# A change to a kernel

A Trainium2 kernel in Tile. Each change is traced through the code before it is run; then its result is given, and at the end why.

## The inputs

From the reference program:

~~~python
D_MODEL = 1024
BATCH = 1
SEQ = 512
DEPTH = 2
CHUNK = 64
N_MIXERS = 2
POOL_WINDOWS = (2, 4, 8, 16)
POOL_GROUPS = len(POOL_WINDOWS)
POOL_GW = D_MODEL // POOL_GROUPS
N_HEADS = 16
HEAD_DIM = D_MODEL // N_HEADS
LEFT_CHUNKS = 8
BAND_CHUNKS = LEFT_CHUNKS + 1
BAND = BAND_CHUNKS * CHUNK
REL_CLIP = 256
D_FF = 2816
CONV_W = 3
N_A = (DEPTH + 1) // 2
N_B = DEPTH // 2
EPS = 1e-6
kernel_name = "hybrid_pool_chunkattn_convffn"
_drawn_inputs = setup_inputs
def setup_inputs(seed: int = 0) -> dict:
    key = jax.random.key(seed)
    ks = jax.random.split(key, 16)
    f32 = jnp.float32
    D, F = D_MODEL, D_FF
    nrm = lambda k, shape, s: jax.random.normal(k, shape, f32) * s
    return {
        "x": nrm(ks[0], (BATCH, SEQ, D), 1.0),
        "mix_norm": 1.0 + nrm(ks[1], (DEPTH, D), 0.02),
        "ffn_norm": 1.0 + nrm(ks[2], (DEPTH, D), 0.02),
        "pool_w": nrm(ks[3], (N_A, POOL_GROUPS, POOL_GW, POOL_GW), POOL_GW ** -0.5),
        "pool_b": nrm(ks[4], (N_A, D), 0.02),
        "pool_scale": 1.0 + nrm(ks[5], (N_A, D), 0.1),
        "attn_wqkv": nrm(ks[6], (N_B, D, 3 * D), D ** -0.5),
        "attn_q_norm": 1.0 + nrm(ks[7], (N_B, HEAD_DIM), 0.02),
        "attn_k_norm": 1.0 + nrm(ks[8], (N_B, HEAD_DIM), 0.02),
        "attn_rel_bias": nrm(ks[9], (N_B, N_HEADS, 2 * REL_CLIP + 1), 0.1),
        "attn_wo": nrm(ks[10], (N_B, D, D), D ** -0.5),
        "ffn_w_gate": nrm(ks[11], (DEPTH, D, F), D ** -0.5),
        "ffn_w_val": nrm(ks[12], (DEPTH, D, F), D ** -0.5),
        "ffn_conv_w": nrm(ks[13], (DEPTH, CONV_W, F), CONV_W ** -0.5),
        "ffn_conv_b": nrm(ks[14], (DEPTH, F), 0.02),
        "ffn_w_out": nrm(ks[15], (DEPTH, F, D), F ** -0.5),
    }
def setup_inputs(seed=0):
    import zlib
    import numpy as np
    out = dict(_drawn_inputs(seed))
    spreads = {}
    factors = {'mix_norm': 3.529,
     'ffn_norm': 3.197,
     'pool_b': 2.811,
     'attn_q_norm': 8.0,
     'attn_k_norm': 8.0,
     'attn_rel_bias': 6.862,
     'ffn_conv_b': 4.829}
    for name, (base, spread) in spreads.items():
        noise = np.random.default_rng([zlib.crc32(name.encode()), seed]).standard_normal(out[name].shape)
        drawn = base * np.exp(spread * noise) if base else spread * noise
        out[name] = __import__('jax').numpy.asarray(drawn.astype(out[name].dtype))
    for name, factor in factors.items():
        out[name] = (out[name] * factor).astype(out[name].dtype)
    return out
~~~

## The kernel

This version passes the check below. Parts that the changes do not touch are left out, as marked.

~~~python
from contextlib import ExitStack, nullcontext
import concourse.bass as bass
import concourse.tile as tile
from concourse import mybir
from concourse._compat import with_exitstack
from concourse.masks import make_identity
F32 = mybir.dt.float32
F32R = mybir.dt.float32r
AF = mybir.ActivationFunctionType
OP = mybir.AluOpType
PSUM = bass.MemoryType.PSUM
P = 128
S = 512
D = 1024
KD = D // P
F = 2816
NF = F // P
H = 16
HD = 64
NPAIR = H // 2
TT = S // P
WINDOWS = (2, 4, 8, 16)
PADW = 16
BANDW = P + PADW
EPS = 1e-6
CLIP = 256
RLEN = 639
NEG = -1e30
HALF = S // 2
LINE, CONST = 512, 128
# ... lines 31 to 39 stand in the diff
PLACES = ("o.x1 q.c5 f.s2 o.x2 f.s3 o.x3 f.b11", "f.a1 f.h2 f.s4 o.l4 q.c6 n.load o.b22", "o.a3 f.h3 f.l2 o.a4 f.b21", "o.c0 f.a2 f.l3 f.a5 o.t4",
          "n.h1 f.h4 o.c1 o.v3 o.c2 o.v4 f.t2", "f.v1 o.c3 n.l1 f.v2 f.t3", "n.s1 o.c4 f.t1")
OUT = ((0, 5), (5, 6), (11, 6), (17, 5))
GM = 6
WAIT, HOLD = (0, 2, 4, 4), 3
C_MIXN = (0, 8)
C_FFNN = (16, 24)
C_PB, C_PS = 32, 40
C_CW = (48, 48 + 4 * NF)
C_QN = 48 + 8 * NF
C_KN = C_QN + 1
NCOL = C_KN + 1
@with_exitstack
def trunk(ctx: ExitStack, tc: tile.TileContext, xt, xT, cols, band, edge, poolw, gv, wout, wqk, wv, wo, rel, out):
    nc = tc.nc
    consts = ctx.enter_context(tc.tile_pool(name="consts", bufs=1))
    wp = ctx.enter_context(tc.tile_pool(name="wp", bufs=3))
    act = ctx.enter_context(tc.tile_pool(name="act", bufs=1))
    tmp = ctx.enter_context(tc.tile_pool(name="tmp", bufs=1))
    dram = ctx.enter_context(tc.tile_pool(name="dram", bufs=1, space=bass.MemoryType.DRAM))
    ps = ctx.enter_context(tc.tile_pool(name="ps", bufs=1, space=PSUM))
    X = [act.tile([P, S], F32, name=f"X{k}") for k in range(KD)]
    set1 = [act.tile([P, S], F32R, name=f"one{k}") for k in range(2 * KD)]
    two = [act.tile([P, 2 * S], F32R, name=f"two{k}") for k in range(KD)]
    set2 = [two[k // 2][:, k % 2 * S:(k % 2 + 1) * S] for k in range(2 * KD)]
    def psum(tag, name, bufs=2):
        return ps.tile([P, S], F32, name=name, tag=tag, bufs=bufs)
    tmp.tile([P, 32], F32, name="fill1")
    def g_tile(name):
        return tmp.tile([P, S], F32, name=name, tag="g", bufs=6)
    def split(raw, hi, lo, eng=None, eng_hi=None):
        if eng_hi:
            eng_hi.tensor_copy(hi, raw)
        else:
            nc.scalar.activation(hi, raw, AF.Copy)
        return (eng or nc.vector).tensor_sub(lo, raw, hi.bitcast(F32))
    def split_scaled(src, scale, hi, lo):
        nc.scalar.activation(hi, src, AF.Copy, scale=scale)
        nc.vector.scalar_tensor_tensor(lo, src, scale, hi.bitcast(F32), op0=OP.mult, op1=OP.subtract)
    def load_split(src, n, name, pool=None, eng=None, tag=(None, None), eng_hi=None):
        raw = wp.tile([P, 1024], F32, name=f"{name}_r", tag="wr")
        if pool:
            hi, lo = (pool.tile([P, n], F32R, name=f"{name}_{c}", tag=t, bufs=2 if t == "as" else 1) for c, t in zip("hl", tag))
        else:
            hi, lo = (wp.tile([P, 1024], F32R, name=f"{name}_{c}", tag=f"w{c}", bufs=2) for c in "hl")
        nc.sync.dma_start(raw[:, :n] if len(src.shape) == 2 else raw.rearrange("p (a b) -> p a b", a=src.shape[1]), src)
        split(raw[:, :n], hi[:, :n], lo[:, :n], eng, eng_hi)
        return hi, lo
    def mm3(o, sh, sl, mh, ml, first, last, **how):
        yield nc.tensor.matmul(o, sh, mh, start=first, stop=False, **how)
        yield nc.tensor.matmul(o, sh, ml, start=False, stop=False, **how)
        yield nc.tensor.matmul(o, sl, mh, start=False, stop=last, **how)
    def run(steps):
        step = None
        for step in steps:
            pass
        return step
    def rsqrt(a, y, t):
        nc.scalar.activation(t, a, AF.Ln)
        seed = nc.scalar.activation(y, t, AF.Exp, scale=-0.5)
        nc.vector.scalar_tensor_tensor(t, y, -0.5, y, op0=OP.mult, op1=OP.mult)
        nc.vector.tensor_mul(t, t, a)
        return seed, nc.vector.scalar_tensor_tensor(y, t, 1.5, y, op0=OP.add, op1=OP.mult)
    def small(name, n, tag="nw"):
        return tmp.tile([P, n], F32, name=name, tag=f"{tag}{n}", bufs=4)
    def sumsq(k, acc, name):
        sq = g_tile(f"{name}_sq{k}") if k else acc
        nc.scalar.activation(sq, X[k], AF.Square)
        if k:
            nc.gpsimd.tensor_add(acc, acc, sq)
    def frame_rstd(acc, name, then=None):
# ... lines 111 to 113 left out
        a, y, t_ = (small(f"{name}_{c}", TT) for c in "ayt")
        nc.vector.tensor_scalar(a, st[:, :TT], 1.0 / D, EPS, op0=OP.mult, op1=OP.add)
        if then:
            then()
        return y, *rsqrt(a, y, t_)
    def on_all(y, name, then=None):
        rb = psum("S", f"{name}_rb", 4)
        for t in range(TT):
            nc.tensor.transpose(rb[:, t * P:(t + 1) * P], y[:, t:t + 1].to_broadcast([P, P]), ident)
# ... lines 123 to 129 left out
    def mixer(sp):
        nc.scalar.preload_act_table_set("natural_log_exp_and_others")
        XT = [sp.tile([P, D], F32, name=f"xt{t}") for t in range(TT)]
# ... lines 133 to 135 left out
        rs = sp.tile([H, RLEN], F32, name="rs")
# ... lines 137 to 144 left out
        raws = [wp.tile([P, 1024], F32, name=f"gv0_0_{i}_r", tag="wr") for i in range(2)]
        for i in range(2):
            nc.sync.dma_start(raws[i], gv[0, 0, i])
        for k in range(KD):
            nc.sync.dma_start(X[k], xT[:, k, :])
# ... lines 150 to 163 left out
        a, y, t_ = (small(f"n0_{c}", TT) for c in "ayt")
        junk = [sp.tile([P, D], mybir.dt.bfloat16, name=f"junk{t}") for t in range(TT)]
        def squares(t, on_act, c=slice(0, D), at=None):
            o = ss[:, t:t + 1] if at is None else ss[:, at:at + 1]
            if on_act:
                nc.scalar.activation(junk[t][:, c], XT[t][:, c], AF.Square, scale=D ** -0.5, accum_out=o)
            else:
                nc.vector.tensor_tensor_reduce(out=junk[t][:, c], in0=XT[t][:, c], in1=XT[t][:, c], scale=1.0 / D, scalar=0.0,
                                               op0=OP.mult, op1=OP.add, accum_out=o)
        def hi(t, c=slice(0, D)):
            nc.scalar.activation(two[t][:, c], XT[t][:, c], AF.Copy, scale=y[:, t:t + 1])
        def lo(t):
            nc.vector.scalar_tensor_tensor(two[TT + t], XT[t], y[:, t:t + 1], two[t].bitcast(F32), op0=OP.mult, op1=OP.subtract)
        def eps(c):
            nc.vector.tensor_scalar(a[:, c], ss[:, c], EPS, None, op0=OP.add)
# ... lines 179 to 181 left out
        nc.vector.scalar_tensor_tensor(a[:, 0:1], ss[:, 0:1], EPS, ss[:, TT:TT + 1], op0=OP.add, op1=OP.add)
        nc.vector.tensor_copy(bd0[:, :, :BANDW], bd)
        rsqrt(a[:, 0:1], y[:, 0:1], t_[:, 0:1])
        nc.scalar.activation(bdr[:, :, P:P + BANDW], bd, AF.Copy)
# ... lines 186 to 193 left out
        rsqrt(a[:, 1:2], y[:, 1:2], t_[:, 1:2])
# ... lines 195 to 199 left out
        rsqrt(a[:, 2:TT], y[:, 2:TT], t_[:, 2:TT])
        pw = [sp.tile([P, 4 * S], F32R, name=f"pw{c}") for c in "hl"]
        zs = [slice(z * 1024, (z + 1) * 1024) for z in range(2)]
        nc.scalar.activation(pw[0][:, zs[0]], pwr[:, zs[0]], AF.Copy)
# ... lines 204 to 209 left out
        nc.scalar.activation(pw[0][:, zs[1]], pwr[:, zs[1]], AF.Copy)
        bs = consts.tile([P, KD], F32, name="bs")
        nc.vector.tensor_mul(bs, col[:, C_PB:C_PB + KD], col[:, C_PS:C_PS + KD])
        for k in range(4):
            nc.gpsimd.tensor_add(X[k], X[k], bs[:, k:k + 1].to_broadcast([P, S]))
        def bias(k):
            nc.scalar.activation(X[k], X[k], AF.Identity, bias=bs[:, k:k + 1])
# ... lines 217 to 244 left out
        def square(k):
            if k:
                sq.append(g_tile(f"f0_sq{k}"))
            nc.scalar.activation(sq[k], X[k], AF.Square)
            if 0 < k < 4:
                nc.gpsimd.tensor_add(acc, acc, sq[k])
        def parts_of(k):
            split_scaled(X[k], col[:, C_FFNN[0] + k:C_FFNN[0] + k + 1], set1[k], set1[KD + k])
        second = [(two[2 + 4 * i], two[3 + 4 * i]) for i in range(2)]
        for k in range(KD):
# ... lines 255 to 257 left out
            for c in range(2):
                s = slice(j * P, (j + 1) * P)
                run(mm3(o_, hi[:, c, s], lo[:, c, s], set1[2 * g + c], set1[KD + 2 * g + c], c == 0, c == 1))
            nc.vector.scalar_tensor_tensor(X[k], o_, col[:, C_PS + k:C_PS + k + 1], X[k], op0=OP.mult, op1=OP.add)
            if k in (1, 2):
                split(raws[k - 1], *first[k - 1])
# ... lines 264 to 267 left out
            if k == KD - 1:
                nc.scalar.activation(second[0][0], XT[0], AF.Copy)
# ... lines 270 to 273 left out
        nc.scalar.activation(second[1][0], XT[1], AF.Copy)
# ... lines 275 to 279 left out
        nc.gpsimd.tensor_scalar(rs[:, :384], rs[:, :384], -1.0, None, op0=OP.mult)
        nc.gpsimd.tensor_copy(rs[:, 384:], rs[:, 383:384].to_broadcast([H, RLEN - 384]))
        nc.gpsimd.dma_start(rdram, rs)
        nc.gpsimd.tensor_scalar(gq[:, 0:1], col[:, C_QN:C_QN + 1], -0.125, None, op0=OP.mult)
# ... lines 284 to 290 left out
    rdram = dram.tile([H, RLEN], F32, name="rdram")
    ET = mybir.EngineType
    with tc.tile_pool(name="start", bufs=1) as sp, tc.manual_schedule(engines={ET.PE, ET.DVE, ET.Activation, ET.Pool, ET.SP}):
        first, second, acc0 = mixer(sp)
    def prepare(XS, c, name):
        acc = g_tile(f"{name}_acc")
        for k in range(KD):
            split_scaled(X[k], col[:, c + k:c + k + 1], XS[k], XS[KD + k])
# ... lines 299 to 301 left out
    def ffn(l, first, pool, acc, summed=None):
# ... lines 303 to 316 left out
        def parts(raw, n, name, out_=False, later=False):
            if out_:
                hi, lo = (out_tile(f"{name}_{c}", c) for c in "hl")
            elif next(ring) == "w":
                hi, lo = (wp.tile([P, 1024], F32R, name=f"{name}_{c}", tag=f"w{c}", bufs=2) for c in "hl")
            else:
                hi, lo = (pool.tile([P, 1024], F32R, name=f"{name}_{c}", tag=f"b{c}", bufs=1) for c in "hl")
            if later:
                nc.scalar.activation(hi[:, :n], raw[:, :n], AF.Copy)
                return hi, lo, lambda: nc.vector.tensor_sub(lo[:, :n], raw[:, :n], hi[:, :n].bitcast(F32))
            split(raw[:, :n], hi[:, :n], lo[:, :n])
            return hi, lo
        def weights(f, i):
            return parts(raw_tile(f"gv{l}_{f}_{i}", gv[l, f, i]), 1024, f"gv{l}_{f}_{i}")
        def hidden(f, a, finish):
# ... lines 332 to 335 left out
            for j in range(1, 3):
                nc.vector.scalar_tensor_tensor(c[:, j:], a[:, :S - j], cw[2 - j], c[:, j:], op0=OP.mult, op1=OP.add)
# ... lines 338 to 345 left out
            nc.scalar.activation(slot[f][0], c, AF.Copy)
            yield
            nc.vector.tensor_sub(slot[f][1], c, slot[f][0].bitcast(F32))
        def early():
            o, w, at = {}, {}, 0
            n = KIND.count("u")
            units = [(f, k, i) for f in range(n) for k in range(KD) for i in range(2)]
            units[2 * KD:] = [(1, k, i) for i in range(2) for k in range(KD)]
            for at, (f, k, i) in enumerate(units):
                if f not in w:
                    if f == 1 and l == 0:
                        w[f] = second
                    else:
                        w[f] = []
                        for j in range(2):
                            with tc.issue_after((known if j else summed).ins) if f else nullcontext():
                                w[f].append(weights(f, j) if f else first[j])
# ... lines 363 to 366 left out
                if at == (19, 14)[l]:
                    order = tc.manual_schedule(engines={ET.DVE, ET.Activation}) if l == 0 else nullcontext()
                    order.__enter__()
                    then = (None, None)
                    if l == 0:
                        third = [parts(raw_tile(f"gv{l}_2_{i}", gv[l, 2, i]), 1024, f"gv{l}_2_{i}", later=True) for i in range(2)]
                        ready[2] = [(hi, lo) for hi, lo, _ in third]
# ... lines 374 to 376 left out
                if at == (22, 18)[l]:
# ... lines 378 to 380 left out
                    order.__exit__(None, None, None)
                hi, lo = w[f][i]
                s = slice(k * P, (k + 1) * P)
                run(mm3(o[f, i], hi[:, s], lo[:, s], set1[k], set1[KD + k], k == 0, k == KD - 1))
            for f in range(n):
# ... lines 386 to 391 left out
                run(hidden(f, a, finish))
            return h, seed, known, made
        B, ready = {}, {}
        def blocks(R):
            h = [x[:, z * S:(z + 1) * S] for x in (sum_tile("ha"), sum_tile("hb")) for z in range(2)]
            h += [out_tile(f"h{c}{z}", c).bitcast(F32)[:, :S] for z in range(2) for c in "hl"]
            with tc.high_priority(), tc.manual_schedule(engines={mybir.EngineType.DVE}):
                for k in range(KD + 2):
                    if k < KD:
                        nc.vector.scalar_tensor_tensor(h[k], X[k], col[:, C_FFNN[l] + k:C_FFNN[l] + k + 1], R, op0=OP.mult, op1=OP.mult)
# ... lines 402 to 414 left out
        def whole(raw, i, j, names):
            made = split(raw, *(slots[c][4 * i + j] for c in range(2)))
# ... lines 417 to 419 left out
        def plain(f):
            o = []
            for i in range(2):
                with ExitStack() as after:
# ... lines 424 to 426 left out
                    hi, lo = ready[f][i] if f in ready else weights(f, i)
                o.append(psum("S", f"gv{l}_{f}_{i}", 4))
                for k in range(KD):
                    s = slice(k * P, (k + 1) * P)
                    mm = run(mm3(o[i], hi[:, s], lo[:, s], *(slots[c][4 * (k % 4) + k // 4] for c in range(2)), k == 0, k == KD - 1))
                    if k % 2 and k < KD - 1:
                        yield mm
                if i == 0:
                    yield mm
            run(hidden(f, o[0], lambda c: nc.vector.tensor_mul(c, o[1], c)))
            yield mm
        def apart(f):
# ... lines 439 to 445 left out
            def product(hl, z, name):
                hi, lo = hl
                tag = next(banks)
                o = psum(tag, f"st{l}_{f}_{name}", 4 if tag == "S" else 2)[:, :HALF]
                cs = [slice((4 * z + i) * P, (4 * z + i + 1) * P) for i in range(4)]
                for i, c in enumerate(cs):
                    run(mm3(o, hi[:, c], lo[:, c], B[i, name][:, 0], B[i, name][:, 1], i == 0, i == 3))
                return o
# ... lines 454 to 457 left out
            w = parts(g, 1024, f"g1_{f}")
            nc.scalar.activation(x1, product(w, 0, "b11"), AF.Copy)
            yield
            nc.vector.tensor_add(a[:, :HALF], x1, product(w, 1, "b21"))
            yield
            w = parts(sa, 1024, f"g2_{f}")
            nc.scalar.activation(x5, product(w, 0, "t1"), AF.Copy)
            yield
            nc.vector.tensor_add(y6, x1, product(w, 1, "t2"))
            nc.vector.tensor_add(y5, y6, x5)
            yield
            w = parts(sb, 1024, f"g3_{f}")
            nc.vector.tensor_add(a[:, HALF:], y5, product(w, 0, "b22"))
            yield
            o = product(w, 1, "t3")[:, None, :].to_broadcast([P, 2, HALF])
            nc.vector.tensor_add(val.rearrange("p (h s) -> p h s", h=2), y.rearrange("p (h s) -> p h s", h=2), o)
            w = parts(a22, 512, f"g4_{f}")
            yield
            nc.vector.tensor_add(val[:, :HALF], val[:, :HALF], product(w, 0, "t4"))
            run(hidden(f, a, lambda c: nc.vector.tensor_mul(c, val, c)))
            yield
        def strassen(f):
# ... lines 480 to 485 left out
            def product(o, hl, z, name, first):
                hi, lo = hl
                cs = [slice((4 * z + i) * P, (4 * z + i + 1) * P) for i in range(4)]
                how = {"skip_group_check": not first}
                if not wide:
                    for i, c in enumerate(cs):
                        run(mm3(o[:, 0], hi[:, c], lo[:, c], B[i, name][:, 0], B[i, name][:, 1], first and i == 0, i == 3, **how))
                    return
                for i, c in enumerate(cs):
                    nc.tensor.matmul(o, hi[:, c], B[i, name], start=first and i == 0, stop=False, **how)
                for i, c in enumerate(cs):
                    nc.tensor.matmul(o[:, 0], lo[:, c], B[i, name][:, 0], start=False, stop=i == 3, **how)
            def flat(o):
                return o.rearrange("p c n -> p (c n)")
            def copy(x, o):
                if wide:
                    nc.scalar.activation(x, flat(o), AF.Copy)
                else:
                    nc.scalar.activation(x[:, :HALF], o[:, 0], AF.Copy)
            def add(x, o):
                if wide:
                    nc.vector.tensor_add(x, x, flat(o))
                else:
                    nc.vector.tensor_add(x[:, :HALF], x[:, :HALF], o[:, 0])
# ... lines 510 to 513 left out
            def load():
                nonlocal raws
                raws = [raw_tile(f"gv{l}_{f}_{i}", gv[l, f, i]) for i in range(2)]
            @step
            def h1():
                nonlocal w1
                w1 = parts(raws[0], 1024, f"g1_{f}", later=True)
# ... lines 521 to 524 left out
            def s1():
                nonlocal sa, sb
                sa, sb = (sum_tile(f"s{x}{f}") for x in "ab")
                nc.vector.tensor_add(sb[:, :S], raws[1][:, :S], raws[1][:, S:])
            @step
            def s2():
                nc.vector.tensor_sub(sa[:, :S], sb[:, :S], raws[0][:, :S])
            @step
            def s3():
                nc.vector.tensor_sub(sa[:, S:], raws[0][:, :S], raws[1][:, :S])
            @step
            def b11():
                nonlocal main
                main = bank("S", "m")
                product(main, w1[:2], 0, "b11", True)
            @step
            def a1():
                nonlocal a
# ... lines 543 to 545 left out
            def s4():
                nc.vector.tensor_sub(sb[:, S:], raws[0][:, S:], sa[:, :S])
            @step
            def h2():
                nonlocal w2
                w2 = parts(sa, 1024, f"g2_{f}", later=True)
# ... lines 552 to 555 left out
            def h3():
                nonlocal w3
                w3 = parts(sb, 1024, f"g3_{f}", later=True)
# ... lines 559 to 562 left out
            def b21():
                nonlocal side
                side = bank("P", "b")
                product(side, w1[:2], 1, "b21", True)
            @step
            def a2():
                add(a, side)
# ... lines 570 to 573 left out
            def t2():
                product(main, w2[:2], 0, "t2", False)
            @step
            def h4():
                nonlocal w4
                w4 = [tmp.tile([P, S], F32R, name=f"g4_{f}_{c}", tag="g", bufs=6) for c in "hl"]
                nc.scalar.activation(w4[0], raws[1][:, S:], AF.Copy)
            @step
            def l4():
                nc.vector.tensor_sub(w4[1], raws[1][:, S:], w4[0].bitcast(F32))
            @step
            def v1():
                nonlocal val
# ... lines 587 to 592 left out
            def t3():
                nonlocal side
                side = bank("S", "t")
                product(side, w2[:2], 1, "t3", True)
            @step
            def t1():
                product(main, w3[:2], 0, "t1", False)
            @step
            def x1():
                nonlocal x
# ... lines 603 to 605 left out
            def x2():
                add(x, side)
# ... lines 608 to 611 left out
            def b22():
                product(main, w3[:2], 1, "b22", False)
            @step
            def a3():
                nc.scalar.activation(a[:, HALF:], main[:, 0], AF.Copy)
# ... lines 617 to 621 left out
            def t4():
                product(side, w4, 0, "t4", False)
# ... lines 624 to 631 left out
            def c0():
                nonlocal gate
# ... lines 634 to 637 left out
            t["c6"] = lambda: run(gate)
            raws = w1 = w2 = w3 = w4 = sa = sb = main = side = a = val = x = gate = None
# ... lines 640 to 644 left out
        def output(g):
# ... lines 646 to 648 left out
            def halves(d):
                w.append(parts(asked.pop((g, d)), m * P, f"ow{l}_{g}_{d}", True, True))
# ... lines 651 to 658 left out
            for d in range(KD):
# ... lines 660 to 662 left out
                for i in range(m):
# ... lines 664 to 670 left out
                    yield from mm3(o, w[d][0][:, s], w[d][1][:, s], *slot[b + i], i == 0, i == m - 1)
                for fs in (slice(0, S),) if l == 0 or g < len(OUT) - 1 or d < KD - 1 else (slice(0, HALF), slice(HALF, S)):
                    nc.vector.tensor_add(X[d][:, fs], o[:, fs], X[d][:, fs])
                    if l == 1 and g == len(OUT) - 1:
                        nc.sync.dma_start(out[d * P:(d + 1) * P, fs], X[d][:, fs])
        def tour():
# ... lines 677 to 681 left out
            def place(f, k):
                for word in PLACES[k].split():
                    x, name = word.split(".")
                    step = steps_of(f + "qofn".index(x) - 2).get(name)
                    if step:
                        step()
            for f in range(KIND.index("s"), NF + 2):
                if f == KIND.index("s"):
                    for g in range(f):
                        if KIND[g] == "p":
                            yield from plain(g)
# ... lines 693 to 698 left out
                for k in range(7):
                    if (f, k) == (ORDERED, 0):
                        order.enter_context(tc.manual_schedule(engines={ET.DVE, ET.Activation, ET.SP}))
                    place(f, k)
                    if steps_of(f - 1 if k in (1, 3) else f):
                        yield
                    if (f, k) == (NF, 3):
                        order.close()
        with tc.manual_schedule(engines={mybir.EngineType.PE}):
            h, seed, known, made = early()
            queue, left, n = [], 0, 0
            order = ExitStack()
# ... lines 711 to 718 left out
            ends = [seq.index((b + m - 1, True)) + 1 for b, m in OUT]
            steps = tour()
            for g, (b, m) in enumerate(OUT):
                points = ends[g] - (ends[g - 1] if g else 0)
                hold = HOLD * 3 * OUT[g - 1][1] if g == len(OUT) - 1 else 0
                todo = left
                for at in range(1, points + 1):
# ... lines 726 to 733 left out
                    if at > wait:
                        due = (todo - hold) * (at - wait) // (points - wait)
                        while todo - left < due:
                            next(queue[0])
                            left -= 1
                if g == len(OUT) - 1:
                    run(steps)
                if g:
                    run(queue.pop(0))
                queue.append(output(g))
                next(queue[0])
                left = KD * 3 * m
            next(queue[0])
            run(queue.pop(0))
    def attention():
        XS = set2
        acc = prepare(XS, C_MIXN[1], "n1")
        O2 = {}
# ... lines 752 to 760 left out
        def products(ov, w, name, eng=None, evict=None):
            for kk in range(4):
                hi, lo = load_split(w[kk], 1024, f"{name}_{kk}", eng=eng)
                for c, t in [(c, t) for c in range(2) for t in range(TT)] if kk < 3 else [(c, t) for t in range(TT) for c in range(2)]:
# ... lines 765 to 767 left out
                    yield from mm3(ov[t], XS[k][:, q], XS[KD + k][:, q], hi[:, s], lo[:, s], k == 0, k == KD - 1)
                    if kk == 3 and c and evict:
                        evict(t)
        def project(c, banks="PQ"):
            nonlocal rcol
            ov = [psum(banks[t // 2], f"qk{c}_{t}", BANKS[banks]) for t in range(TT)]
            ss, a, y, t_ = (big.tile([P, 8 * TT], F32, name=f"qk{c}_{v}", tag="nw", bufs=4) for v in "sayt")
            s3, a3, y3 = (v.rearrange("p (t h) -> p t h", t=TT) for v in (ss, a, y))
            def squares(t):
                sq = g_tile(f"zs{c}_{t}")
                nc.scalar.activation(sq, Z[c, t].rearrange("p h d -> p (h d)"), AF.Square)
                nc.vector.tensor_reduce(s3[:, t, :], sq.rearrange("p (h d) -> p h d", d=HD), axis=mybir.AxisListType.X, op=OP.add)
            def evict(t):
# ... lines 781 to 784 left out
                else:
                    nc.scalar.activation(flat, ov[t], AF.Copy)
                late.append(lambda: squares(t))
            yield from products(ov, wqk[c], f"wqk{c}", nc.gpsimd if c else None, evict)
            if c == 0:
                rcol = frame_rstd(acc, "n1")[0]
                nc.vector.scalar_tensor_tensor(r2, rcol, 1.0 / HD, rcol, op0=OP.mult, op1=OP.mult)
            def norms():
                nc.vector.tensor_mul(a3, s3, r2[:, :, None].to_broadcast([P, TT, 8]))
                nc.vector.tensor_scalar(a, a, EPS, None, op0=OP.add)
                rsqrt(a, y, t_)
                nc.vector.tensor_mul(y3, y3, rcol[:, :, None].to_broadcast([P, TT, 8]))
                for t in range(TT):
                    nc.gpsimd.tensor_mul(Z[c, t], Z[c, t], y3[:, t, :, None].to_broadcast([P, 8, HD]))
            late.append(norms)
        def values(half, banks):
            ov = [psum(banks[t // 2], f"v{half}_{t}", BANKS[banks]) for t in range(TT)]
            def evict(t):
                for hh in range(2):
                    V[t, 2 * half + hh] = vt = set1[(t * 2 + half) * 2 + hh].rearrange("p (h a d) -> p h a d", h=4, a=2)
                    v4 = ov[t][:, hh * 256:(hh + 1) * 256].rearrange("p (h d) -> p h d", d=HD)
                    for e in range(2):
                        split_scaled(v4[:, e::2, :], rcol[:, t:t + 1], vt[:, e::2, e, :], vt[:, e::2, 1 - e, :])
            yield from products(ov, wv[half], f"wv{half}", evict=evict)
        def last_output(after):
            for d in range(KD):
                hi, lo = w[18 + d // 4]
                o = psum("PQ"[d % 2], f"wo{d}_6")
                for p in (6, 7):
                    s = slice((d % 4 * 2 + p - 6) * P, (d % 4 * 2 + p - 5) * P)
                    yield from mm3(o, hi[:, s], lo[:, s], XS[p], XS[KD + p], p == 6, p == 7)
                nc.vector.tensor_add(X[d], o, X[d])
                if d == 0:
                    parts(19)
                after(d)
        def channel_major(p, i):
# ... lines 821 to 828 left out
            nc.scalar.activation(zs, zt, AF.Copy, scale=gq[:, i:i + 1])
            yield
            nc.scalar.activation(zh, zs, AF.Copy)
# ... lines 832 to 848 left out
        def tile_of(h, t):
# ... lines 850 to 859 left out
            nc.vector.tensor_tensor_reduce(out=s_, in0=sc[:, :n], in1=BT[h % 2][:, :n][:, ::-1], scale=1.0,
                                           scalar=3e38, op0=OP.add, op1=OP.min, accum_out=mx[:, 0:1])
            yield "bias"
            nc.scalar.activation(s_, s_, AF.Exp, scale=-1.0, bias=mx[:, 0:1], accum_out=mx[:, 1:2])
            yield "exp"
            nc.vector.reciprocal(mx[:, 2:3], mx[:, 1:2])
            yield "recip"
            nc.scalar.activation(s_, s_, AF.Copy, scale=mx[:, 2:3])
            yield "scale"
            tp = psum("S", f"tp{h}_{t}", 4)
            for j in range(t + 1):
                nc.tensor.transpose(tp[:, j * P:(j + 1) * P], s_[:, j * P:(j + 1) * P], ident)
            yield "turn"
            hi, lo = (x[:, t:4 * t + 1:3] for x in PT[h % 2])
            tq = tp[:, :n].rearrange("p (j q) -> p j q", q=P)
            nc.scalar.activation(hi, tq, AF.Copy)
            yield "hi"
            nc.vector.tensor_sub(lo, tq, hi.bitcast(F32))
            yield "lo"
        def mix(h):
            p, e = divmod(h, 2)
            hs = slice(e * HD, (e + 1) * HD)
            oo = psum("S", f"oo{h}", 4)
            if p not in O2:
                O2[p] = big.tile([P, S], F32, name=f"o2_{p}", tag="o2", bufs=4)
            for c in range(2):
                for j in range(TT):
                    nc.tensor.matmul(oo[:, j * P:], V[j, h // 4][:, h % 4].rearrange("p a d -> p (a d)"),
                                     PT[e][c][:, 4 * j:3 * j + TT].rearrange("p t q -> p (t q)"),
                                     start=j == 0 and c == 0, stop=j == TT - 1 and c == 1)
            ob = g_tile(f"ob{h}")
            other = slice(HD - e * HD, 2 * HD - e * HD)
            def copy():
                nc.scalar.activation(ob[hs], oo[other], AF.Copy)
                later("D", add)
            def add():
                nc.vector.tensor_add(O2[p][hs], oo[hs], ob[hs])
                if e:
                    mixed.add(p)
                    split_pairs()
            later("A", copy)
        Z, QK, SM = {}, {}, {}
        rcol, r2, late = None, small("r2", TT), []
        run(project(0, "SS"))
        while late:
            late.pop(0)()
        run(values(0, "PQ"))
# ... lines 907 to 913 stand in the diff
            raws[k] = wp.tile([P, 1024], F32, name=f"hw{k}_r", tag="wr")
            src = sources[k]
# ... lines 916 to 937 stand in the diff
            if k + 2 < len(sources):
                ask(k + 2)
        def project_heads(c):
            ov = {}
            sums = {}
            def copy(t):
                Z[c, t] = z = big.tile([P, 8, HD], F32, name=f"z{c}_{t}", tag="z", bufs=8)
                flat = z.rearrange("p h d -> p (h d)")
                if t % 2:
                    nc.vector.tensor_copy(flat, ov[t])
                else:
                    nc.scalar.activation(flat, ov[t], AF.Copy)
                copied.add((c, t))
                later("A", lambda: square(t))
            def square(t):
                if not sums:
                    sums.update((v, big.tile([P, 8 * TT], F32, name=f"qk{c}_{v}", tag="nw", bufs=4)) for v in "sayt")
                sq = g_tile(f"zs{c}_{t}")
                nc.scalar.activation(sq, Z[c, t].rearrange("p h d -> p (h d)"), AF.Square)
                later("D", lambda: reduce(t, sq))
            def three(v):
                return sums[v].rearrange("p (t h) -> p t h", t=TT)
# ... lines 960 to 980 stand in the diff
            for kk in range(4):
                k = 4 * (c - 1) + kk
                hi, lo = w[k]
                n = 0
                for c2, t in [(c2, t) for c2 in range(2) for t in range(TT)] if kk < 3 else [(c2, t) for t in range(TT) for c2 in range(2)]:
                    if t not in ov:
                        assert c == 1 or (c - 1, t) in copied, (c, t, place, copied, waiting)
                        ov[t] = psum("PQ"[t // 2], f"qk{c}_{t}")
                    x = 2 * kk + c2
# ... lines 990 to 995 stand in the diff
                            parts(k + 1)
                        yield mm
                    if kk == 3 and c2:
# ... lines 999 to 1039 stand in the diff
        def fill(upto):
            nonlocal cur, done
            while cur < len(fillers):
                g, n, a, b = fillers[cur]
                due = n * (upto - a) / (b - a)
                if cur == 3:
                    due = 104 * (upto - a) / (nb - a) if upto < nb else 104 + 5.6 * (upto - nb) if upto < nb + 5 else 132 + 3 * (upto - nb - 5)
                while done < min(due, n):
                    next(g)
                    done += 1
                if upto < b:
                    return
                run(g)
                cur, done = cur + 1, 0
        gens = {}
        def step(j, name):
            if 0 <= j < nb:
                if j not in gens:
                    assert all((tiles_[j][0] // 2, i) in QK for i in range(2))
                    gens[j] = tile_of(*tiles_[j])
                assert next(gens[j]) == name
# ... lines 1061 to 1069 stand in the diff
        def split_pairs():
            nonlocal split_asked
            while split_asked in mixed and len(used) > 8 + split_asked // 2:
                split_pair(split_asked)
                split_asked += 1
        def stages(p, i):
            g = channel_major(p, i)
            assert p // 2 == 0 or p // 2 in scaled
            next(g)
            def scale():
                next(g)
# ... lines 1081 to 1088 stand in the diff
            fill(0)
# ... lines 1090 to 1108 stand in the diff
                step(i - LAG - 1, "lo")
                step(i - 1, "recip")
                extra("D")
                fill(i + 0.9)
                j2 = i - LAG - LAGM
                if 0 <= j2 < nb and j2 % TT == TT - 1:
# ... lines 1115 to 1125 stand in the diff
    def last_pairs(rest, c, name):
        def parts_of(k):
            split_scaled(X[k], col[:, c + k:c + k + 1], set1[k], set1[KD + k])
        sq = []
        def square(k):
            sq.append(big.tile([P, S], F32, name=f"{name}_sq{k}", tag="a", bufs=2) if k > 5 else g_tile(f"{name}_sq{k}"))
            nc.scalar.activation(sq[k], X[k], AF.Square)
        def add(k):
            return nc.vector.tensor_add(sq[0], sq[0], sq[k])
        def behind(d):
            if d:
                parts_of(d - 1)
            if 1 < d < KD - 1:
                square(d - 2)
        with tc.manual_schedule(engines={mybir.EngineType.DVE}):
            run(rest(behind))
            add(1)
            parts_of(KD - 1)
            for k in range(KD - 3, KD):
                square(k)
            for k in range(2, KD):
                summed = add(k)
        acc = sq[0]
        return acc, summed
    with tc.tile_pool(name="b0", bufs=1) as big:
        ffn(0, first, big, acc0)
    with tc.tile_pool(name="ba", bufs=1) as big:
        rest = attention()
    with tc.tile_pool(name="b1", bufs=1) as big:
        first = first_weights(1, big)
        ffn(1, first, big, *last_pairs(rest, C_FFNN[1], "f1"))
def kernel(x, mix_norm, ffn_norm, pool_w, pool_b, pool_scale, attn_wqkv, attn_q_norm, attn_k_norm,
           attn_rel_bias, attn_wo, ffn_w_gate, ffn_w_val, ffn_conv_w, ffn_conv_b, ffn_w_out):
    import numpy as np
    import concourse.bacc as bacc
    from concourse.bass_utils import run_bass_kernel_spmd
    def tiles(v):
        return np.asarray(v).reshape(-1, P).T
    def chunks(w, ko, mo):
        w = np.asarray(w)
        kk, m = w.shape
        return w.reshape(kk // P, P, m // mo, mo).transpose(2, 1, 0, 3).reshape(m // mo, P, (kk // P) * mo)
    xt = np.asarray(x)[0].reshape(TT, P, D)
    lag = np.arange(P + PADW)[None, :] - np.arange(P)[:, None]
    band = np.stack([((lag >= 0) & (lag < w)) / w - (lag == 0) for w in WINDOWS], 1).astype(np.float32)
    i, j = np.arange(PADW)[:, None], np.arange(PADW)[None, :]
    edge = np.stack([np.where((i <= j) & (j < w - 1), 1.0 / (j + 1) - 1.0 / w, 0.0) for w in WINDOWS], 1).astype(np.float32)
    xT = np.asarray(x)[0].T.reshape(KD, P, S).transpose(1, 0, 2)
    cols = [tiles(mix_norm[0]), tiles(mix_norm[1]), tiles(ffn_norm[0]), tiles(ffn_norm[1]),
            tiles(pool_b[0]), tiles(pool_scale[0])]
    for l in range(2):
        per = [np.asarray(ffn_conv_w[l][j]).reshape(NF, P) for j in range(3)] + [np.asarray(ffn_conv_b[l]).reshape(NF, P)]
        cols.append(np.stack(per, 0).transpose(2, 1, 0).reshape(P, 4 * NF))
    cols += [np.concatenate([np.asarray(v[0])] * 2)[:, None] for v in (attn_q_norm, attn_k_norm)]
    poolw = np.asarray(pool_w)[0].reshape(4, 2, P, 256).transpose(2, 0, 1, 3).reshape(P, 4, 512)
    gv = np.stack([np.stack([chunks(ffn_w_gate[l], D, P), chunks(ffn_w_val[l], D, P)], 1) for l in range(2)])
    wout = np.stack([chunks(ffn_w_out[l], F, P) for l in range(2)])
    wqkv = np.asarray(attn_wqkv)[0]
    wqk = wqkv[:, :2 * D].reshape(4, 2, P, 2, 4, 256).transpose(4, 0, 2, 1, 3, 5).reshape(4, 4, P, 2 * S)
    wv = wqkv[:, 2 * D:].reshape(4, 2, P, 2, S).transpose(3, 0, 2, 1, 4).reshape(2, 4, P, 2 * S)
    wo = chunks(np.asarray(attn_wo)[0], D, P)
# ... lines 1187 to 1192 left out
    res = nc.dram_tensor("outT", (D, S), F32, kind="ExternalOutput").ap()
# ... lines 1194 to 1197 left out
~~~

## The check

Each version is built for the chip and then run in the instruction-level simulator with its race detector on. The run must end, and the outputs must be finite and agree with the reference within bounds. A version can fail by a data race, a semaphore race, a deadlock, NaN or inf, wrong values, a read of memory that it has not written, or a refusal by the build. The simulator fills memory that was never written with NaN and refuses most reads of bytes that still belong to an earlier tile. Tile gives a tile its slot at its first write; tiles of one tag take their slots in the order in which the code first writes them, while other ready work may be reordered; a deadlock over slots is found when the kernel is built.

## Change 1, to the kernel above

~~~diff
--- before.py
+++ after.py
@@ -31,9 +31,9 @@
 WARM = 15
 BANKS = {"PQ": 2, "SS": 4}
 LAG, LAGM = 3, 2
-FE = (3.5, 19.5, 35.5)
+FE = (3, 19, 35)
 FO = LAG + 6
-CM = (1, 2)
+CM = ((0, 1), (2, 3))
 KIND = "uuppp" + "s" * 17
 WIDE = range(7, NF)
 ORDERED = 7
@@ -907,7 +907,8 @@
         for i in range(2):
             run(channel_major(0, i))
         biases(0)
-        w, raws = {}, {}
+        w, raws, ready = {}, {}, set()
+        place = 0
         sources = [wqk[c, kk] for c in range(1, 4) for kk in range(4)]
         sources += [wo[d:d + n, :, a:b].rearrange("d p m -> p d m") for a, b, n in ((0, 4 * P, 2), (4 * P, 6 * P, 4), (6 * P, KD * P, 4)) for d in range(0, KD, n)]
         def ask(k):
@@ -916,22 +917,33 @@
             nc.sync.dma_start(raws[k] if len(src.shape) == 2 else raws[k].rearrange("p (a b) -> p a b", a=src.shape[1]), src)
         def parts(k):
             w[k] = [wp.tile([P, 1024], F32R, name=f"hw{k}_{c}", tag=f"w{c}", bufs=2) for c in "hl"]
-            split(raws[k], *w[k], None if k == 19 else nc.gpsimd, nc.gpsimd if 12 <= k < 19 else None)
+            hi, lo = w[k]
+            ready.add(k)
+            def make_hi():
+                nc.scalar.activation(hi, raws[k], AF.Copy)
+            def make_lo():
+                (nc.gpsimd if 12 <= k < 19 else nc.vector).tensor_sub(lo, raws[k], hi.bitcast(F32))
+                ready.add(k)
+            if place == 0 or k == 19:
+                make_hi()
+                make_lo()
+            else:
+                ready.discard(k)
+                later("A", lambda: (make_hi(), later("G" if k >= 12 else "D", make_lo)))
         run(values(1, "SS"))
         ask(0)
         ask(1)
         parts(0)
         tiles_ = [(h, t) for h in range(H) for t in range(TT)]
         nb = len(tiles_)
-        place = 0
-        waiting = {"A": [], "D": [], "S": []}
+        waiting = {"A": [], "D": [], "G": [], "S": []}
         mixed, kept, moved, scaled = set(), set(), set(), set()
         def later(engine, fn, n=1):
             waiting[engine].append((place + n, fn))
         def extra(engine, all_=False):
             n = 0
             q = waiting[engine]
-            while q and q[0][0] <= place and (n == 0 or all_ or n < 2 and (place < 16 or len(q) > (1 if engine == "D" else 3))):
+            while q and q[0][0] <= place and (n == 0 or all_ or n < 2 and (place < 16 or len(q) > (1 if engine in "DG" else 3))):
                 q.pop(0)[1]()
                 n += 1
         def chunk(k):
@@ -960,21 +972,22 @@
             def reduce(t, sq):
                 nc.vector.tensor_reduce(three("s")[:, t, :], sq.rearrange("p (h d) -> p h d", d=HD), axis=mybir.AxisListType.X, op=OP.add)
                 if t == TT - 1:
-                    later("D", norm)
+                    later("G", norm)
             def norm():
-                nc.vector.tensor_mul(three("a"), three("s"), r2[:, :, None].to_broadcast([P, TT, 8]))
-                nc.vector.tensor_scalar(sums["a"], sums["a"], EPS, None, op0=OP.add)
+                nc.gpsimd.tensor_mul(three("a"), three("s"), r2[:, :, None].to_broadcast([P, TT, 8]))
+                nc.gpsimd.tensor_scalar(sums["a"], sums["a"], EPS, None, op0=OP.add)
                 later("A", seed)
             def seed():
                 nc.scalar.activation(sums["t"], sums["a"], AF.Ln)
                 nc.scalar.activation(sums["y"], sums["t"], AF.Exp, scale=-0.5)
-                later("D", better)
+                later("G", better)
             def better():
                 a, y, t_ = (sums[v] for v in "ayt")
-                nc.vector.scalar_tensor_tensor(t_, y, -0.5, y, op0=OP.mult, op1=OP.mult)
-                nc.vector.tensor_mul(t_, t_, a)
-                nc.vector.scalar_tensor_tensor(y, t_, 1.5, y, op0=OP.add, op1=OP.mult)
-                nc.vector.tensor_mul(three("y"), three("y"), rcol[:, :, None].to_broadcast([P, TT, 8]))
+                nc.gpsimd.tensor_mul(t_, y, y)
+                nc.gpsimd.tensor_mul(t_, t_, a)
+                nc.gpsimd.tensor_scalar(t_, t_, -0.5, 1.5, op0=OP.mult, op1=OP.add)
+                nc.gpsimd.tensor_mul(y, t_, y)
+                nc.gpsimd.tensor_mul(three("y"), three("y"), rcol[:, :, None].to_broadcast([P, TT, 8]))
                 for t in range(TT):
                     nc.gpsimd.tensor_mul(Z[c, t], Z[c, t], three("y")[:, t, :, None].to_broadcast([P, 8, HD]))
                 scaled.add(c)
@@ -990,6 +1003,7 @@
                     s, q = slice(c2 * S, (c2 + 1) * S), slice(t * P, (t + 1) * P)
                     for mm in mm3(ov[t], XS[x][:, q], XS[KD + x][:, q], hi[:, s], lo[:, s], x == 0, x == KD - 1):
                         n += 1
+                        assert k in ready
                         if n == 1:
                             chunk(k)
                         if n == 8:
@@ -999,41 +1013,30 @@
                         later("D" if t % 2 else "A", lambda t=t: copy(t))
                 used.append(k)
         def output_heads(ps_, k, nd, late):
-            o = {}
+            o, left = {}, {d: len(ps_) for d in range(KD)}
+            last = ps_[-1]
+            order = [(d, p) for d in range(late) for p in ps_[:-1]] + [(d, last) for d in range(late)]
+            order += [(d, p) for d in range(late, KD) for p in ps_]
             count = 0
-            def product(d, p):
-                nonlocal count
-                assert p in kept
+            for d, p in order:
+                assert p in kept and k + d // nd in ready
                 if d not in o:
                     o[d] = psum("PQ"[d % 2], f"wo{d}_{ps_[0]}")
                 hi, lo = w[k + d // nd]
                 s = slice((d % nd * len(ps_) + p - ps_[0]) * P, (d % nd * len(ps_) + p - ps_[0] + 1) * P)
-                for mm in mm3(o[d], hi[:, s], lo[:, s], XS[p], XS[KD + p], p == ps_[0], p == ps_[-1]):
+                for mm in mm3(o[d], hi[:, s], lo[:, s], XS[p], XS[KD + p], p == ps_[0], p == last):
+                    if count % 24 == 0:
+                        chunk(k + count // 24)
+                    if count % 24 == (15 if late and count // 24 == 1 else 8):
+                        parts(k + count // 24 + 1)
                     count += 1
-                    if count % 24 == 1:
-                        chunk(k + count // 24)
-                    if count % 24 == 8:
-                        parts(k + count // 24 + 1)
                     yield mm
-            def add(d):
-                later("D", lambda: nc.vector.tensor_add(X[d], o[d], X[d]))
-            for d in range(0, KD, late):
-                for p in ps_[:-1] if late > 1 and d == 0 else ps_:
-                    for e in range(d, d + late) if late > 1 and d == 0 else (d,):
-                        yield from product(e, p)
-                if late > 1 and d == 0:
-                    for e in range(late):
-                        yield from product(e, ps_[-1])
-                        add(e)
-                else:
-                    add(d)
-                    for e in range(d + 1, d + late):
-                        for p in ps_:
-                            yield from product(e, p)
-                        add(e)
+                left[d] -= 1
+                if not left[d]:
+                    later("D", lambda d=d: nc.vector.tensor_add(X[d], o[d], X[d]))
         def outputs():
-            yield from output_heads(range(4), 12, 2, 2)
-            yield from output_heads((4, 5), 16, 4, 1)
+            yield from output_heads(range(4), 12, 2, 3)
+            yield from output_heads((4, 5), 16, 4, 0)
         copied, used = set(), []
         fillers = [(project_heads(1), 96, -3, FE[0]), (project_heads(2), 96, FE[0], FE[1]), (project_heads(3), 96, FE[1], FE[2]), (outputs(), 144, FE[2], nb + FO)]
         cur, done = 0, 0
@@ -1061,9 +1064,9 @@
         def split_pair(p):
             def hi():
                 nc.scalar.activation(XS[p], O2[p], AF.Copy)
-                later("D", lo)
+                later("G", lo)
             def lo():
-                nc.vector.tensor_sub(XS[KD + p], O2[p], XS[p].bitcast(F32))
+                nc.gpsimd.tensor_sub(XS[KD + p], O2[p], XS[p].bitcast(F32))
                 kept.add(p)
             later("A", hi)
         split_asked = 0
@@ -1081,8 +1084,10 @@
                 later("A", high)
             def high():
                 next(g)
+                later("G", low)
+            def low():
                 next(g)
-                later("S", lambda: run(g), 5 if i else 4)
+                later("S", lambda: run(g), 4 if i else 3)
             later("A", scale)
         order = {mybir.EngineType.PE, mybir.EngineType.DVE, mybir.EngineType.Activation, mybir.EngineType.Pool, mybir.EngineType.SP}
         with tc.manual_schedule(engines=order):
@@ -1090,19 +1095,22 @@
             for i in range(nb + LAG + LAGM):
                 place = 2 * i
                 step(i, "scores")
-                if i % 4 == 2 and i // 4 + 1 < H:
+                if i % 4 == 0 and i // 4 + 1 < H:
                     biases(i // 4 + 1)
                 extra("S")
+                extra("G")
                 step(i - LAG - 1, "hi")
                 step(i - 1, "exp")
                 extra("A")
                 extra("D")
                 step(i, "bias")
                 fill(i + 0.45)
-                if i % 8 in CM and i // 8 + 1 < NPAIR:
-                    stages(i // 8 + 1, CM.index(i % 8))
+                steps_at = CM[i // 8 % 2]
+                if i % 8 in steps_at and i // 8 + 1 < NPAIR:
+                    stages(i // 8 + 1, steps_at.index(i % 8))
                 place = 2 * i + 1
                 extra("S")
+                extra("G")
                 step(i - 2, "scale")
                 extra("A")
                 step(i - LAG, "turn")
@@ -1115,11 +1123,12 @@
                     mix(tiles_[j2][0])
                 fill(i + 1)
                 split_pairs()
-            while waiting["A"] or waiting["D"] or cur < len(fillers):
+            while waiting["A"] or waiting["D"] or waiting["G"] or cur < len(fillers):
                 place += 1
                 assert not waiting["S"]
                 extra("A", True)
                 extra("D", True)
+                extra("G", True)
                 fill(min(place / 2 + 0.5, nb + FO))
         assert len(kept) == NPAIR
         return last_output
~~~

### Trace

1. Hunks in order.
   - Constants: `FE` drops from (3.5, 19.5, 35.5) to (3, 19, 35). `CM` becomes two pairs chosen by head-pair parity.
   - `place = 0` and a set `ready` are created earlier. `parts` splits into `make_hi` (ACT) and `make_lo` (Pool or DVE), both deferred after place 0. Tags wh, wl, wr.
   - A queue "G" joins `waiting` and `extra`.
   - `norm` and `better` move from DVE to Pool.
   - `assert k in ready` is added to the projections.
   - `output_heads` is rewritten: order, counters, three open accumulators, tags P and Q.
   - `split_pair`'s low part moves to Pool.
   - `stages` gets a separate `low` stage. `biases` moves from `i % 4 == 2` to `i % 4 == 0`. The drain loop includes G.

2. Names. `parts(0)` runs before `later` and `waiting` exist. With `place == 0` it takes `make_hi(); make_lo()`, so neither is touched. `parts` reads `place` as a variable of `attention`, which the main loop reassigns there, so the closure sees current values. `lambda: (make_hi(), later(...))` captures `k`, `hi`, `lo` per call, and `d=d` binds the add. No unbound or stale name.

3. First trips of the deferred split. Filler 0 is 96 matmuls over [-3, 3], 16 per unit. `fill(0)` issues 48 (k=0,1), so `parts(1)` and `parts(2)` go directly. `fill(0.45)` has due 55.2 and issues 56, whose eighth matmul of k=2 calls `parts(3)` at place 0, also direct. `fill(2)` at place 3 issues matmul 80, which calls `parts(4)`: discarded from ready, queued on A for place 4. Ahead of it on A are the pair-1 `high` and `copy(0)`; two pops are allowed under place 16, so it runs at place 5 and its low part is queued on D for place 6. At i=3, place 6, `extra("D")` precedes `fill(3.45)`, the first to touch k=4. The assert holds, with no spare place, unless the unprinted `biases` adds A entries.

4. Middle trip. At 6 matmuls per i there are 16 matmuls between n=8 and the next k, about 5.3 places. After place 16, A pops one entry per place, two while more than three remain. An entry at position 4 takes about four places, then D one more. That fits, though narrowly. A miss would be a builder assertion, not a silent read of an unwritten `lo`.

5. Are PSUM slots of the earlier projection free? For c=2, t=0 is first used at place 6, after `copy(0)` at place 4; t=1 at place 7, after its copy at 5; t=2 at place 8, with its copy on A at 6; t=3 later still. The line `assert c == 1 or (c - 1, t) in copied` confirms each. `output_heads` has no such assert: o[0] opens at place 70, when t=0's copy, queued near place 64, should be issued. o[1] opens at count 9 (place about 75) and o[2] at count 18 (about 80), past the copies of t=2 and t=1.

6. `output_heads(range(4), 12, 2, 3)` by hand. Counts 0-26 do d=0,1,2 with p=0..2; 27-35 add p=3; d=3 is 36-47; d=4 starts at 48. Each d meets p=0 first and p=3 last, so start and stop are right. o[0] and o[2] share tag P with two buffers; o[1] is in Q and o[3] takes Q's second. Separate tiles mean separate banks, so interleaved open groups do not clear one another's bits; the Trainium skill's PSUM page makes that a hazard only within one bank and quadrant. o[4] at 48 needs o[0], whose add is queued at count 30, about ten places earlier.

7. Weight slots there. `parts(13)` fires at count 8, needed at 18. With 8, `parts(14)` would come directly behind w[12]'s last use, count 32; the `15` moves it to count 39, clear of it, and w[14] is first read at 48. `parts(15)` is at 56 after w[13] ends at 47; `parts(16)` at 80 after w[14] ends at 71. In the second call, 17 is at count 8 and 18 at 32, after w[16] ends at 23. Raw requests stay two chunks ahead with three slots, and each evicted raw has had its low part issued. No cycle among wh, wl or wr.

8. Is XS[p] ready, and safe to overwrite? p=3 needs head 7, mixed at i=36 (place 73). Copy, add, hi and lo take about four to ten places; count 27 is at i about 42.5 (place 85). `assert p in kept` polices it. p=5 is mixed at i=52 and needed near 62.6. Overwriting remains gated by `len(used) > 8 + split_asked // 2`, which follows the last projection reading that chunk.

9. Legality of Pool work. `norm`, `better`, the pair low part and `make_lo` for k from 12 to 18 read only SBUF tiles (`sums`, `Z`, `rcol`, `r2`, `O2`, `XS`, raws, `w`), so the Trainium skill's rule that GpSimd cannot reach PSUM is not met. Here every operand keeps its partition, and Tile tracks the dependencies. The arithmetic is unchanged: y·(1.5 − 0.5·y²·a).

10. `biases(h+1)` at i=4h writes index (h+1)%2, last read by head h−1 at `step(4h-1, "bias")`, already issued. Its body is left out. `stages` even pairs start at i%8=2, so pair 2 is at place 20, with c=1's scaling ending near 13; pair 4 is at 52 against about 45; pair 6 at 84 against about 78. `p // 2 in scaled` holds. For odd pairs, i%8=0 comes after the last scores of pair p−2, so those buffers are past their readers.

11. Could the PSUM tag S, four buffers, run out? The channel-major allocation is left out; suppose it uses S. Around i=0, 1 of an odd pair: transposed tile, `oo`, one transpose awaiting scale, plus one new tile make four. Five needs a backlog of three on A at that moment, and would be a possible stall. The printed lines do not show one.

12. Drain. The loop continues while A, D, G or fillers remain, so `make_lo(18)` is issued before `last_output` reads w[18]; k=19 goes direct. The final adds are queued when the generators finish and are drained.

13. Weighing. No certain fault was found. The riskiest new access is the matmul reading a deferred `lo`; `assert k in ready` closes it, since Tile then orders an already issued write. Residual risks are a ready assert missing by one place, or a slot stall on S. The forecast is a pass.

Verdict before the run: it passes the check (chance of passing: 77 in 100).

### Result

The version read memory that it had not written, or went out of bounds.

~~~text
RuntimeError: Attempt to read data for sbuf tensor qk2_s_4802 (id: 684) accessed memory that's potentially conflicting with
  - qk1_s_4338 (line 966, id: 612)
~~~

## Trying a fix

`qk2_s` is `sums["s"]` of `project_heads(2)`. Line 966, in `sums.update(...)`, belongs to `qk1_s`, the slot's former tile. `norm` reads all four slices, but `reduce(3)` queues it whether or not the others ran. Recounted, with `biases` unseen: the deferred `make_hi` and other A entries delay `copy(2)`, due at 37, to place 39. `copy(3)` on D runs at 38, so `square(3)` precedes `square(2)`. At 42 `reduce(3)` queues `norm`. At 43 `extra("G")` runs it before `extra("D")` issues `reduce(2)`; slice 2 still belongs to `qk1_s`. The line that set this off is `later("G", norm)`: on D, `norm` stood behind `reduce(2)`. The repair must wait for all four reductions; counting them keeps Pool's work and covers c=3, whose order recurs 32 places later.

~~~diff
--- before.py
+++ after.py
@@ -952,5 +952,5 @@
         def project_heads(c):
             ov = {}
-            sums = {}
+            sums, reduced = {}, set()
             def copy(t):
                 Z[c, t] = z = big.tile([P, 8, HD], F32, name=f"z{c}_{t}", tag="z", bufs=8)
@@ -972,5 +972,6 @@
             def reduce(t, sq):
                 nc.vector.tensor_reduce(three("s")[:, t, :], sq.rearrange("p (h d) -> p h d", d=HD), axis=mybir.AxisListType.X, op=OP.add)
-                if t == TT - 1:
+                reduced.add(t)
+                if len(reduced) == TT:
                     later("G", norm)
             def norm():
~~~

`norm` now follows all four slice writes in any order of the queues, so every byte read belongs to `qk2_s`. For c=2 it moves from place 43 to about 44, and `better` ends near 46, before pair 4's assert at place 52; c=3 has similar room before 84. No tile or space is added. A later fault, hidden because the run stopped at c=2, remains the main risk. Chance of passing: 86 in 100.

The patched version passed the check.

The pass confirms that counting the four reductions closes the fault; the patch cures it and was not run on a chip. All of the move to Pool stays, and only `norm` waits longer. The place numbers assume that the left-out lines of `biases` and `channel_major` queue nothing on A, and the run does not prove them. The order for c=3 was recounted, not observed: the failing run stopped at c=2. The same lines mend both.

## Why change 1 failed

Tile cannot order a read behind a write that the code issues later; that rule follows from the code and the message. A consumer of several producers therefore has to be issued after all of them.

Before the change, `later("D", norm)` stood in the same FIFO as the reduces, and A was served before D, so a square issued in time put its reduce ahead of `norm`. A also carried no deferred `make_hi`. A chip (not run) would normalize with stale c=1 sums: harm.

The trace in hindsight. Step 9 went wrong at "Tile tracks the dependencies", which holds only for accesses in the order issued. It checked operand legality and, rightly, the formula in `better`, but assumed that every reduce had been issued before `norm`. Step 1 had listed the move to Pool, but no step asked what `t == TT - 1` guarantees. The printed line `later("D" if t % 2 else "A", lambda t=t: copy(t))` lets t=3 overtake t=2.

Step 5 tracked the copies only as PSUM releases, stopping at `copied`, which says nothing of squares or reduces. Step 4 saw that an A entry may wait about four places and declared that a miss would be a builder assertion; that covers `lo` only, since `norm` has no assert.

Step 13 named the deferred `lo` as the riskiest access and wrongly left the early `norm` out of its residual risks. Step 11's slot stall on S was only a possibility; the patched version keeps those lines and passes.

To carry over. When a consumer moves to another software queue, check whether its trigger counts every producer or merely trusts the last index, and whether producers fed through different queues can overtake one another.
